# A change to a kernel

A Trainium2 kernel in raw Bass. Each change is traced through the code before it is run; then its result is given, and at the end why.

## The inputs

From the reference program:

~~~python
D_MODEL = 1024
BATCH = 1
SEQ = 512
DEPTH = 1
HG_HEADS = 8
HG_DK = 128
HG_DV = D_MODEL // HG_HEADS
HG_KW = HG_HEADS * HG_DK
HG_VW = HG_HEADS * HG_DV
CHUNK = 64
CV_WIDTH = D_MODEL
CV_GROUPS = 8
CONV_K = 3
PROJ_WIDTHS = (HG_KW, HG_KW, HG_VW, HG_VW, CV_WIDTH, CV_WIDTH, CV_WIDTH, D_MODEL, D_MODEL)
PROJ_W = sum(PROJ_WIDTHS)
SPLIT_IDX = tuple(int(v) for v in np.cumsum(PROJ_WIDTHS)[:-1])
N_KEYS = 128
N_EXPERTS = N_KEYS * N_KEYS
PK_HEADS = 8
PK_DKEY = 256
PK_HALF = PK_DKEY // 2
PK_TOPK = 16
PEER_BLOCK = 128
PLE_DIM = 256
LN_EPS = 1e-5
RMS_EPS = 1e-6
ALPHA = (2.0 * DEPTH) ** 0.25
BETA = (8.0 * DEPTH) ** -0.25
kernel_name = "hybrid_hgrn2_shortconv_peer_deepnorm"
_drawn_inputs = setup_inputs
def setup_inputs(seed: int = 0) -> dict:
    key = jax.random.key(seed)
    ks = jax.random.split(key, 20)
    f32 = jnp.float32
    nrm = lambda k, shape, s: jax.random.normal(k, shape, f32) * s
    return {
        "x": nrm(ks[0], (BATCH, SEQ, D_MODEL), 1.0),
        "p": nrm(ks[1], (DEPTH, BATCH, SEQ, PLE_DIM), 1.0),
        "w_in": nrm(ks[2], (DEPTH, D_MODEL, PROJ_W), D_MODEL ** -0.5),
        "lb_param": nrm(ks[3], (DEPTH + 1, HG_KW), 0.5),
        "hg_norm_g": 1.0 + nrm(ks[4], (DEPTH, HG_VW), 0.02),
        "conv_w": nrm(ks[5], (DEPTH, CONV_K, CV_WIDTH), CONV_K ** -0.5),
        "conv_b": nrm(ks[6], (DEPTH, CV_WIDTH), 0.02),
        "w_branch_a": nrm(ks[7], (DEPTH, HG_VW, D_MODEL), BETA * HG_VW ** -0.5),
        "w_branch_b": nrm(ks[8], (DEPTH, CV_WIDTH, D_MODEL), BETA * CV_WIDTH ** -0.5),
        "w_out": nrm(ks[9], (DEPTH, D_MODEL, D_MODEL), BETA * D_MODEL ** -0.5),
        "ln1_g": 1.0 + nrm(ks[10], (DEPTH, D_MODEL), 0.02),
        "ln1_b": nrm(ks[11], (DEPTH, D_MODEL), 0.02),
        "pk_w_q": nrm(ks[12], (DEPTH, D_MODEL, PK_HEADS * PK_DKEY), D_MODEL ** -0.5),
        "pk_sub_keys": nrm(ks[13], (DEPTH, PK_HEADS, 2, N_KEYS, PK_HALF), PK_HALF ** -0.5),
        "pk_u": nrm(ks[14], (DEPTH, N_EXPERTS, D_MODEL), D_MODEL ** -0.5),
        "pk_v": nrm(ks[15], (DEPTH, N_EXPERTS, D_MODEL), BETA),
        "ln2_g": 1.0 + nrm(ks[16], (DEPTH, D_MODEL), 0.02),
        "ln2_b": nrm(ks[17], (DEPTH, D_MODEL), 0.02),
        "ple_w_gate": nrm(ks[18], (DEPTH, D_MODEL, D_MODEL), D_MODEL ** -0.5),
        "ple_w_proj": nrm(ks[19], (DEPTH, PLE_DIM, D_MODEL), PLE_DIM ** -0.5),
    }
def setup_inputs(seed=0):
    import zlib
    import numpy as np
    out = dict(_drawn_inputs(seed))
    spreads = {}
    factors = {'hg_norm_g': 5.348, 'conv_b': 4.018, 'ln2_g': 3.176, 'ln2_b': 3.194}
    for name, (base, spread) in spreads.items():
        noise = np.random.default_rng([zlib.crc32(name.encode()), seed]).standard_normal(out[name].shape)
        drawn = base * np.exp(spread * noise) if base else spread * noise
        out[name] = __import__('jax').numpy.asarray(drawn.astype(out[name].dtype))
    for name, factor in factors.items():
        out[name] = (out[name] * factor).astype(out[name].dtype)
    return out
~~~

## The kernel

This version passes the check below. Parts that the changes do not touch are left out, as marked.

~~~python
from contextlib import ExitStack
import concourse.bass as bass
import numpy as np
from concourse import mybir
P = 128
F32 = mybir.dt.float32
F32R = mybir.dt.float32r
U32 = mybir.dt.uint32
ALU = mybir.AluOpType
# ... lines 10 to 16 stand in the diff
    KT = D // P
    HEADS = 8
    CH = 64
    PKH = sub_keys_t.shape[1] // 2
    NK = sub_keys_t.shape[2]
    TOPK = 16
    ALPHA = 2.0 ** 0.25
    LN_EPS, RMS_EPS = 1e-5, 1e-6
    PLE = p_t.shape[2] * P
    UV, DR = 6, 4
    ITEMS = TB * PKH
    BLOCK_ROWS = TOPK * PKH
    ROWS = TOPK * ITEMS
    PIECES = [(0, 1), (1, TB)]
    xf = x.rearrange("a (b p) d -> p (a b) d", p=P)
    ctx = ExitStack()
    with ctx:
        K = 1024
        at = nc.sbuf_base + (-nc.sbuf_base) % 64
        def place(name, shape, dt, offset):
            return nc.alloc_sbuf_tensor_at(name, [P] + shape, dt, offset=offset)
# ... lines 38 to 44 left out
        o_misc = o_conv + 2 * (SEQ - P + 8) * 4
# ... lines 46 to 49 left out
        oT = place("oT", [KT, SEQ], F32, o_mix)
        ycT = place("ycT", [KT, SEQ], F32, o_mix + 16 * K)
        gaT = place("gaT", [KT, SEQ], F32, o_mix + 32 * K)
        gbT = place("gbT", [KT, SEQ], F32, o_mix + 48 * K)
        xTh = place("xTh", [KT, SEQ], F32R, o_xt)
        xTl = place("xTl", [KT, SEQ], F32R, o_xt + 16 * K)
        xT = place("xT", [KT, SEQ], F32, o_xt + 16 * K)
        raw = place("raw", [4, KT, CW], F32, o_raw)
        raw_w = place("raw_w", [2, KT, CW], F32, o_w)
        def slot(i):
            return raw[:, i] if i < 4 else raw_w[:, i - 4]
# ... lines 61 to 63 left out
        def scratch(name, shape, offset, dt=F32):
            return place(name, shape, dt, offset)
        e_pos = scratch("e_pos", [2, SEQ], o_mix + 32 * K)
        qe = scratch("qe", [2, SEQ], o_mix + 36 * K)
        ke = scratch("ke", [2, SEQ], o_mix + 40 * K)
        og_silu = scratch("og_silu", [2, SEQ], o_mix + 48 * K)
        vT_sb = scratch("vT_sb", [SEQ], o_mix + 52 * K)
# ... lines 71 to 73 left out
        o_sq = scratch("o_sq", [SEQ], o_mix + 62 * K)
        z0 = o_ring
        sg_pos = scratch("sg_pos", [SEQ], z0)
        sg_neg = scratch("sg_neg", [SEQ], z0 + 2 * K)
        log_f = scratch("log_f", [SEQ], z0 + 4 * K)
        bcum = scratch("bcum", [SEQ], z0 + 6 * K)
        held = scratch("held", [P], z0 + 8 * K)
        e_neg = scratch("e_neg", [SEQ], z0 + 10 * K)
        sg_og = scratch("sg_og", [SEQ], z0 + 12 * K)
        chunk_mask = scratch("chunk_mask", [SEQ], z0 + 14 * K)
        rms_ln = scratch("rms_ln", [SEQ], z0 + 16 * K)
        rms_r = scratch("rms_r", [SEQ], z0 + 18 * K)
# ... lines 86 to 97 left out
        ch_tok = scratch("ch_tok", [HW], z0 + 41 * K)
        u_tok = scratch("u_tok", [HW], z0 + 43 * K)
        cb_tok = scratch("cb_tok", [HW], z0 + 45 * K)
        u_pad = scratch("u_pad", [2, SEQ - P + 2], o_conv)
        x_raw = scratch("x_raw", [KT, SEQ], o_mix + 16 * K)
        misc = [o_misc]
        def small(name, shape, dt=F32):
            t = place(name, shape, dt, misc[0])
            misc[0] += -(-int(np.prod(shape)) * 4 // 32) * 32
            return t
        ident = small("ident", [P])
        NV = 2 * HEADS + HEADS + 3 * KT + KT
        vecs = small("vecs", [NV])
        lb_m = small("lb_m", [HEADS])
        lb_e = small("lb_e", [2, HEADS])
        lb = small("lb", [HEADS])
        one_lb = small("one_lb", [HEADS])
        mid = small("mid", [2, TB])
        e_mid = small("e_mid", [2, TB])
        lb0, lb1 = vecs[:, 0:HEADS], vecs[:, HEADS:2 * HEADS]
# ... lines 118 to 123 stand in the diff
        ln2 = [ln2_gain[:], ln2_bias[:]]
        pT = place("pT", [PLE // P, P], F32, o_mix + 19 * K)
        x2 = place("x2", [D], F32, o_mix + 20 * K)
        x2T = place("x2T", [KT, P], F32, o_mix + 24 * K)
        gate = place("gate", [D], F32, o_mix + 28 * K)
        w_gate = place("w_gate", [KT, D], F32, o_mix + 32 * K)
        acc = oT[:, :, 0:P]
        x1T0 = ycT[:, :, 0:P]
        w_ple = place("w_ple", [PLE // P, D], F32, o_raw + 16 * K)
        carry = small("carry", [KT, 2])
        cand = small("cand", [TOPK * TOPK])
        hot = small("hot", [TOPK * TOPK])
        best = small("best", [2, TOPK])
        best_i = small("best_i", [2, TOPK], U32)
        top = small("top", [TOPK])
        pos = small("pos", [TOPK], U32)
        pos_hi, pos_lo = small("pos_hi", [TOPK], U32), small("pos_lo", [TOPK], U32)
        sel = small("sel", [2, TOPK])
        idx = small("idx", [2, TOPK], U32)
        top_e = small("top_e", [TOPK])
        e_sum, e_rec = small("e_sum", [1]), small("e_rec", [1])
        weight = small("weight", [2, TOPK])
        dots = small("dots", [2 * TOPK])
        gelu = small("gelu", [4])
        coef = small("coef", [8])
        iota16 = small("iota16", [TOPK])
        diag = small("diag", [DR, P])
        stats = small("stats", [2, 6])
        mean_var = small("mean_var", [2])
        rstd = small("rstd", [2])
        eps_rms = small("eps_rms", [1])
        eps_ln = small("eps_ln", [2])
        psum = ctx.enter_context(nc.psum_tensor("psum", [P, 8, 512], F32))
        B = [psum[:, i, :] for i in range(8)]
        x_cur = psum[:, 2:4, :].rearrange("p a d -> p (a d)")
        def sem(name):
            return ctx.enter_context(nc.semaphore(name))
# ... lines 161 to 166 stand in the diff
        raw_in = [sem(f"raw_in{i}") for i in range(6)]
        consts = sem("consts")
        lb_step = sem("lb_step")
        xt_in = [sem(f"xt_in{k}") for k in range(KT // 2)]
        xh_done, xl_done = sem("xh_done"), sem("xl_done")
        hi_done, lo_done, unit_done = sem("hi_done"), sem("lo_done"), sem("unit_done")
        f_sig, lnf_done, cum_done = sem("f_sig"), sem("lnf_done"), sem("cum_done")
        mid_done, dif_done = sem("mid_done"), sem("dif_done")
        ep_done, en_done, em_done = sem("ep_done"), sem("en_done"), sem("em_done")
        qe_done, ke_done = sem("qe_done"), sem("ke_done")
        vT_done, sgo_done, ogs_done = sem("vT_done"), sem("sgo_done"), sem("ogs_done")
        vtr_done, ktr_done, a_done = sem("vtr_done"), sem("ktr_done"), sem("a_done")
        vtok_done, ktok_done, att_done = sem("vtok_done"), sem("ktok_done"), sem("att_done")
        ds_done, st_done, o_done = sem("ds_done"), sem("st_done"), sem("o_done")
        sq_done, rms_done, rln_done, rr_done = sem("sq_done"), sem("rms_done"), sem("rln_done"), sem("rr_done")
        on_done, oT_done = sem("on_done"), sem("oT_done")
        pad_done = sem("pad_done")
        cv_step = [sem(f"cv_step{i}") for i in range(2)]
        stored = sem("stored")
        t_done = sem("t_done")
# ... lines 187 to 189 left out
        ln1_in = sem("ln1_in")
        ln_step, ln_var, ln_root, ln_rec = sem("ln_step"), sem("ln_var"), sem("ln_root"), sem("ln_rec")
        x1_done = sem("x1_done")
        x1_cur = sem("x1_cur")
        row_in = [sem(f"row_in{i}") for i in range(UV)]
        dot_done, gelu_done, coef_done = sem("dot_done"), sem("gelu_done"), sem("coef_done")
        diag_done, v_used, v_half = sem("diag_done"), sem("v_used"), sem("v_half")
        tk, exp_done, idx_done = sem("tk"), sem("exp_done"), sem("idx_done")
        rec_done, weight_done = sem("rec_done"), sem("weight_done")
        acc_step = sem("acc_step")
        acc_out = sem("acc_out")
        gate_in, ple_in, ln2_in, p_in = sem("gate_in"), sem("ple_in"), sem("ln2_in"), sem("p_in")
        x2_step, x2_var, x2_root, x2_rec = sem("x2_step"), sem("x2_var"), sem("x2_root"), sem("x2_rec")
        x2_done = sem("x2_done")
        x2_tr, x2T_done = sem("x2_tr"), sem("x2T_done")
        g_mm, g_sig, p_mm, fin_step, x3_done = sem("g_mm"), sem("g_sig"), sem("p_mm"), sem("fin_step"), sem("x3_done")
        block = ctx.enter_context(nc.Block())
        TK, TK_DIFF = 25, 17
        STEPS = 15
        def search_rows(i):
# ... lines 210 to 216 stand in the diff
        UNIT_MM = KT
# ... lines 218 to 231 stand in the diff
        SEARCH = [(i, search_rows(i)) for i in range(1, ITEMS)]
        def shared(r):
            b, k = divmod(r, BLOCK_ROWS)
# ... lines 235 to 241 stand in the diff
        SHARED = [r for r in range(ROWS) if shared(r)]
        SHARED_LAG = 1
        JOBS_FIRST = OUT_ROW[-1]
        ACC_ROW = [BLOCK_ROWS * b + t for b, t in enumerate((BLOCK_ROWS - 2, 118, 44, 44))]
        def shared_to(b):
            return len([q for q in SHARED if q < BLOCK_ROWS * (b + 1)])
        def v_count(r):
            return r + 1 - len([q for q in SHARED if q <= r])
        def v_reader(r):
            if r in SHARED:
                return acc_step, SHARED.index(r) + 1
            return v_used, v_count(r)
        def row_loads(r):
            return 16 * (r // UV + 1)
        FIN_TURN = 5
        FIN_GATE = [8 + n for n in range(2 * KT)]
        FIN_P = [FIN_GATE[-1] + 2 + n for n in range(4)]
        P_BANK = (6, 4)
        LAST_PARTS = [(0, 512), (512, 768), (768, 1024)]
        LAST_BANK = (6, 7, 2)
        CONSTS = 12
        STATES = 2 * TB - 3
        wait_regs = {}
        def wait_apart(eng, semaphore, value):
            if not isinstance(value, int):
                if eng not in wait_regs:
                    wait_regs[eng] = eng.alloc_register("wait_value")
                eng.reg_mov(wait_regs[eng], value)
                value = wait_regs[eng]
                eng.wait_ge(consts, CONSTS)
            eng.wait_ge(semaphore, value)
        Q, FZ, IV, OG, CB, CC, CHH, GA, GB = range(9)
        A_UNITS = 4 * HEADS
        def unit_a(h, j):
            return 4 * h + j
        Z_PARTS = [(CHH, 0), (CC, 0), (CB, 0), (CHH, 1), (CC, 1), (CB, 1), (GA, 0), (GA, 1), (GB, 0), (GB, 1)]
        Z_BANK = [0, 1, 2, 0, 1, 2, 0, 1, 2, 0]
        LOADS = [(("a", hp, j), j) for hp in range(HEADS // 2) for j in range(4)]
        LOADS += [(("z", m, i), 2 * (m % 2) + i) for m in range(len(Z_PARTS)) for i in range(2)]
        LOADS += [(("branch0", n, i), 2 * (n % 2) + i) for n in range(4) for i in range(2)]
        LOADS += [(("out0", 0, i), 4 + i) for i in range(2)]
# ... lines 283 to 289 stand in the diff
        SLOT = dict(LOADS)
        def loaded(*name):
            names = [n for n, slot in LOADS if slot == SLOT[name]]
            return raw_in[SLOT[name]], 16 * (names.index(name) + 1)
        def blocks(pc):
            return range(*PIECES[pc])
        USES, BANK = [], []
        def use(bk, *name):
            USES.append(name)
            BANK.append(bk)
        for m in range(len(Z_PARTS)):
            if m == 5:
                use(3, "ut", 0)
                use(6, "cbt", 0)
            if m == 7:
                use(7, "ut", 1)
            if m == 8:
                use(4, "cbt", 1)
            use(Z_BANK[m], "z", m)
        use(5, "branch0", 0)
# ... lines 310 to 317 left out
        for n in range(EARLY):
            use(UNIT_BANK[n % 4], "unit", n)
        for kh in range(2):
            use(6 + kh, "turn", 0, 0, kh)
        for h in range(4):
            for i in range(4):
                use(6 + i % 2, "query", 0, h, i)
        for r in range(UNIT_END[-1] + 1):
            for h in range(4, PKH):
                for i in range(4):
                    if r == QUERY0_ROW[h] + 2 * (i // 2):
                        use(6 + i % 2, "query", 0, h, i)
            for n in range(len(UNITS)):
                if r == UNIT_END[n]:
                    use(UNIT_BANK[n % 4], "unit", n)
# ... lines 333 to 337 left out
        for h in range(PKH):
            for i in range(4):
                use(4 + i % 2, "query", 1, h, i)
        USE = {name: n for n, name in enumerate(USES)}
        def by_vector_engine(u):
            if u[0] == "z":
                return Z_PARTS[u[1]][0] == CC
            if u[0] == "unit":
                return UNITS[u[1]][0] in (CC, CB)
            return u[0] in ("ut", "cbt", "branch0", "out0", "merge", "out")
        def bank(r):
            return BANK[r]
# ... lines 350 to 356 left out
        def last_in(bk):
            return max(r for r in range(len(USES)) if bank(r) == bk)
        def chunk_end(m):
            if m < 8:
                return USE["merge", 1, m // 2, 2 * (m % 2) + 1] + 1
            return USE["out", 1, m - 8, TB - 1] + 1
        @block.sync
        def _(sp):
            def load(j, hp):
                src = w_a[j, bass.ds(hp, 1)].rearrange("a p h k n -> p (a h) k n")
                sp.dma_start(raw_a[:, j], src).then_inc(raw_in[j], 16)
            sp.dma_start(vecs[:], vec_cols).then_inc(vecs_in, 16)
            sp.dma_start(raw_a[:, 0, 0], w_a[0, 0, :, 0]).then_inc(first_in[0], 16)
            for k in range(KT // 2):
                sp.dma_start(x_raw[:, 2 * k:2 * k + 2, :], x_t[:, 2 * k:2 * k + 2, :]).then_inc(xt_in[k], 16)
            for j in range(1, 4):
                sp.dma_start(raw_a[:, j, 0], w_a[j, 0, :, 0]).then_inc(first_in[j], 16)
            for j in range(4):
                sp.dma_start(raw_a[:, j, 1], w_a[j, 0, :, 1]).then_inc(raw_in[j], 16)
            sp.dma_start(x0_sb[:], xf[:, 0, :]).then_inc(x_in[0], 16)
            with sp.Fori(1, HEADS // 2) as hp:
                for j in range(4):
                    wait_apart(sp, lo_done, 8 * hp - 8 + 5 + j)
# ... lines 380 to 385 stand in the diff
                        sp.wait_ge(lo_done, unit_a(HEADS - 1, 2 * m + i) + 1)
                    else:
                        sp.wait_ge(zl_done, ZQ * (m - 1))
                    fetch(w_in[sect - CB, 2 * q + i], "z", m, i)
            def fetch_pair(src, *name):
                for i in range(2):
                    fetch(src[i], *name, i)
# ... lines 393 to 398 stand in the diff
            fetch_pair(w_out[0:2], "out0", 0)
            sp.wait_ge(t_done, USE["branch0", 1] + 1)
            fetch_pair(w_branch_b[2:4], "branch0", 3)
            sp.dma_start(xT[:, :, P:], x_t[:, :, P:]).then_inc(xT_in, 16)
            def unit_fetch(n):
                sect, c = UNITS[2 * n]
                fetch(w_in[sect - CB, c // 2], "unit", n)
            sp.wait_ge(t_done, USE["branch0", 2] + 1)
            unit_fetch(0)
            unit_fetch(1)
            sp.wait_ge(oT_done, HEADS)
            for i, g in enumerate((ln1_g, ln1_b)):
                sp.dma_start(ln1[i], g[0].partition_broadcast(P).rearrange("p (k t) -> p k t", t=P)).then_inc(ln1_in, 16)
            sp.wait_ge(t_done, USE["branch0", 3] + 1)
            fetch_pair(w_out[2:4], "out0", 1)
            sp.wait_ge(t_done, USE["out0", 0] + 1)
            fetch(pk_w_q[0], "query", 0, 0)
            fetch(pk_w_q[1], "query", 0, 1)
# ... lines 417 to 429 stand in the diff
            def first_parts(n):
                if n < TB:
# ... lines 432 to 449 stand in the diff
                else:
                    sp.wait_ge(t_done, chunk_end(m - 3))
                fetch(src, *name)
            for m in range(8):
                tail_fetch(m, (w_branch_a, w_branch_b)[m % 2][m // 2], "merge", m)
            for c in range(4):
                tail_fetch(8 + c, w_out[c], "out", c)
            def query_fetch(h):
                if h < 2:
                    sp.wait_ge(t_done, chunk_end(9 + h))
                else:
                    sp.wait_ge(t_done, USE["query", 1, h - 2, 1] + 1)
                fetch(pk_w_q[h], "query", 1, h)
            ov = out.rearrange("a (b p) d -> p (a b) d", p=P)
            def store(b):
                sp.wait_ge(x3_done, b + 1)
                sp.dma_start(ov[:, b, :], x2[:]).then_inc(stored, 16)
            def load_p(b):
                sp.dma_start(pT[:], p_t[b]).then_inc(p_in, 16)
            query_fetch(0)
# ... lines 470 to 520 left out
        def _(act):
            def hi(n, s, kind_slot, half, loads):
# ... lines 523 to 528 left out
                nc.scalar.activation(w_hi[:, s], raw_a[:, kind_slot, half],
                                     ACT.Copy).then_inc(hi_done, 1)
            def rms_tail(h):
                act.wait_ge(rms_done, h + 1)
                if not (isinstance(h, int) and h < 1):
                    act.wait_ge(oT_done, h)
# ... lines 535 to 587 left out
            def zh(n):
                m, kq = divmod(n, ZQ)
                if kq == 0:
                    for i in range(2):
                        act.wait_ge(*loaded("z", m, i))
# ... lines 593 to 599 left out
            def z_out(m):
                sect, q = Z_PARTS[m]
                r = USE["z", m]
                act.wait_ge(t_done, r + 1)
                if sect in (GA, GB):
                    act.wait_ge(oT_done, HEADS)
                    dst, f = (ga_tok if sect == GA else gb_tok)[:, q * HW:(q + 1) * HW], ACT.Sigmoid
                elif sect == CHH:
# ... lines 608 to 614 left out
                nc.scalar.activation(dst, B[bank(r)][:], f).then_inc(t_act, 1)
# ... lines 616 to 657 left out
            def mix_out(kh):
                r = USE["mixt", kh]
                act.wait_ge(t_done, r + 1)
                nc.scalar.activation(mixT[:, 4 * kh:4 * kh + 4, :].rearrange("p k t -> p (k t)"), B[bank(r)][:],
                                     ACT.Copy).then_inc(t_act, 1)
            def unit_out(n):
                sect, c = UNITS[n]
                r = USE["unit", n]
                act.wait_ge(t_done, r + 1)
                src = B[bank(r)][:, 0:SEQ - P]
                if sect == CHH:
# ... lines 669 to 672 left out
                else:
                    t = gaT if sect == GA else gbT
                    nc.scalar.activation(t[:, c, P:], src, ACT.Tanh, scale=0.5).then_inc(t_act, 1)
            def turn_out(pc, b):
                for kh in range(2):
# ... lines 678 to 680 left out
                    nc.scalar.activation(dst, B[bank(r)][:].rearrange("p (k t) -> p k t", t=P), ACT.Copy).then_inc(t_act, 1)
            def query_out(pc, h, parts=range(4)):
                bs = blocks(pc)
                n = P * len(bs)
                for i in parts:
                    r = USE["query", pc, h, i]
                    act.wait_ge(t_done, r + 1)
                    src = B[bank(r)][:, 0:n]
                    o = qhT[pc][:, i, 0:n] if i < 2 else scores[:, i - 2, h, bs[0] * P:bs[0] * P + n]
# ... lines 690 to 723 left out
            def tail_row(r):
                for h in range(4, PKH):
# ... lines 726 to 729 left out
                for n in range(len(UNITS)):
                    if n >= EARLY and r == UNIT_END[n] + 1 and not by_vector_engine(("unit", n)):
                        unit_out(n)
                for b in range(1, TB):
                    if r == NORM_ROW[b] + 1:
                        root_of(b, ln_var, ln_root, True)
                    if r == TURN_ROW[b] + 1:
                        turn_out(1, b)
                for h in range(PKH):
                    for a in range(2):
                        if r == QUERY_ROW[h][KT * a + KT - 1] + 1:
                            query_out(1, h, [a])
                    if r == SCORE_ROW[h] + 1:
# ... lines 743 to 754 left out
            for n in range(EARLY):
# ... lines 756 to 786 left out
        def _(dve):
# ... lines 788 to 802 left out
            def lo(n, s, slot, half):
                dve.wait_ge(hi_done, n + 1)
                V.tensor_tensor(w_lo[:, s], raw_a[:, slot, half],
# ... lines 806 to 809 left out
            def final(h, s):
# ... lines 811 to 816 left out
                V.tensor_tensor(oh, oh, og_silu[:, s], ALU.mult).then_inc(oT_done, 1)
# ... lines 818 to 886 left out
            def u_of(q):
# ... lines 888 to 892 left out
                V.tensor_tensor(u_tok[:], B[bank(r)][:], ch_tok[:], ALU.mult).then_inc(t_dve, 1)
            def conv0(q):
# ... lines 895 to 897 left out
                for i in range(4):
                    c, u = 4 * q + i, B[bank(r)][:, i * P:(i + 1) * P]
                    V.tensor_scalar(ycT[:, c, 0:P], u, conv_w(2, c), conv_w(3, c), ALU.mult, ALU.add).then_inc(yc0_step, 1)
                for i in range(4):
                    c, u = 4 * q + i, B[bank(r)][:, i * P:(i + 1) * P]
                    V.tensor_copy(carry[:, c, :], u[:, P - 2:P]).then_inc(yc0_step, 1)
                for i in range(4):
                    c, u = 4 * q + i, B[bank(r)][:, i * P:(i + 1) * P]
# ... lines 906 to 908 left out
                for i in range(4):
                    c, u = 4 * q + i, B[bank(r)][:, i * P:(i + 1) * P]
# ... lines 911 to 913 left out
            def gate_conv0(q):
# ... lines 915 to 918 left out
                V.tensor_tensor(y, y, B[bank(r)][:].rearrange("p (k t) -> p k t", t=P), ALU.mult).then_inc(t_dve, 1)
            def mix0(n):
# ... lines 921 to 925 left out
                if ab == 0:
                    V.tensor_tensor(mix_tok[:, d], ga_tok[:, d], B[bank(r)][:], ALU.mult).then_inc(t_dve, 1)
                else:
                    V.tensor_tensor(gb_tok[:, d], gb_tok[:, d], B[bank(r)][:], ALU.mult).then_inc(t_dve, 1)
                    dve.wait_ge(*t_reader(r))
                    V.tensor_tensor(mix_tok[:, d], mix_tok[:, d], gb_tok[:, d], ALU.add).then_inc(mix_step, 1)
            def residual0(q):
# ... lines 933 to 936 left out
                V.scalar_tensor_tensor(out=x0_sb[:, d], in0=x0_sb[:, d], scalar=ALPHA, in1=B[bank(r)][:],
# ... lines 938 to 960 left out
            def conv_in(n):
                c = UNITS[n][1]
                r = USE["unit", n]
                u, step = u_pad[:, c % 2], cv_step[c % 2]
                dve.wait_ge(t_done, r + 1)
                dve.wait_ge(*t_reader(USE["unit", n - 2]))
                V.tensor_tensor(u[:, 2:], u[:, 2:], B[bank(r)][:, 0:SEQ - P], ALU.mult).then_inc(t_dve, 1)
                dve.wait_ge(*t_reader(r))
                V.tensor_scalar(ycT[:, c, P:], u[:, 2:], conv_w(2, c), conv_w(3, c), ALU.mult, ALU.add).then_inc(step, 1)
            def conv_tap(n, j):
                c = UNITS[n][1]
# ... lines 972 to 974 left out
                V.scalar_tensor_tensor(out=ycT[:, c, P:], in0=u[:, j:j + SEQ - P], scalar=conv_w(j, c), in1=ycT[:, c, P:],
                                       op0=ALU.mult, op1=ALU.add).then_inc(step, 1)
            def conv_out(n):
                c = UNITS[n][1]
                r = USE["unit", n]
                dve.wait_ge(t_done, r + 1)
                dve.wait_ge(cv_step[c % 2], 3 * (c // 2) + 3)
                V.tensor_tensor(ycT[:, c, P:], ycT[:, c, P:], B[bank(r)][:, 0:SEQ - P], ALU.mult).then_inc(t_dve, 1)
            def merge(pc, c, i):
# ... lines 984 to 987 left out
                g = (gaT, gbT)[i // 2][:, 2 * c + i % 2, t]
                dve.wait_ge(t_done, r + 1)
                if i == 0 and c == 0:
                    dve.wait_ge(*t_reader(USE["unit", len(UNITS) - 1]))
                V.scalar_tensor_tensor(out=g, in0=g, scalar=1.0, in1=B[bank(r)][:, 0:n],
                                       op0=ALU.add, op1=ALU.mult).then_inc(t_dve, 1)
                if i >= 2:
                    k = 2 * c + i - 2
                    dve.wait_ge(*t_reader(r))
                    V.tensor_tensor(gaT[:, k, t], gaT[:, k, t], gbT[:, k, t], ALU.add).then_inc(merged, 1)
            def residual(pc, c, b):
# ... lines 999 to 1003 left out
                V.scalar_tensor_tensor(out=xs, in0=xs, scalar=2.0 * ALPHA, in1=B[bank(r)][:, 0:CW],
# ... lines 1005 to 1043 left out
            def search(i, k):
                base = TK * i
                s = i % 2
                b, h = divmod(i, PKH)
                sc = scores[:, :, h, b * P:(b + 1) * P]
                if k == 0:
                    dve.wait_ge(*t_reader(USE["query", min(i // PKH, 1), i % PKH, 3]))
# ... lines 1051 to 1170 left out
            def tail_row(r):
                for n, (sect, c) in enumerate(UNITS):
                    if sect == CC:
# ... lines 1174 to 1176 left out
                    if sect == CC and r == UNIT_END[n] + 1:
                        conv_in(n)
                    if sect == CB and r == UNIT_END[n] + 1:
                        conv_out(n)
                for n in range(16):
                    if r == MERGE_ROW[KT * n + KT - 1] + 2:
                        merge(1, n // 4, n % 4)
                for n in range(4 * (TB - 1)):
                    if r == OUT_ROW[KT * n + KT - 1] + 2:
# ... lines 1186 to 1200 left out
            for k in range(STEPS):
                search(0, k)
            for r in range(ROWS):
# ... lines 1204 to 1215 left out
                for i, rows in SEARCH:
                    for k2 in range(STEPS):
# ... lines 1218 to 1241 left out
        def _(pe):
            T = nc.tensor
            pe.wait_ge(consts, CONSTS)
            for _ in range(8):
                T.matmul(B[7][:, 0:P], ident[:], ident[:], start=True, stop=True)
            def unit(n, s, bk):
                pe.wait_ge(lo_done, n + 1)
                for k in range(KT):
                    if isinstance(n, int) and n < 2:
                        pe.wait_ge(xl_done, max(k, n) + 1)
                    for i, (w, xx) in enumerate(((w_hi, xTh), (w_lo, xTh), (w_hi, xTl))):
                        last = T.matmul(B[bk][:], w[:, s, k, :], xx[:, k, :], start=(k == 0 and i == 0),
                                        stop=(k == KT - 1 and i == 2))
                last.then_inc(unit_done, 1)
            def turn(g, s):
# ... lines 1257 to 1259 left out
                for b in range(TB):
                    last = T.transpose(B[6][:, b * P:(b + 1) * P], vT_sb[:, b * P:(b + 1) * P], ident[:])
                last.then_inc(vtr_done, 1)
                pe.wait_ge(ke_done, g + 1)
                for b in range(TB - 1):
                    last = T.transpose(B[7][:, b * P:(b + 1) * P], ke[:, s, b * P:(b + 1) * P], ident[:])
# ... lines 1266 to 1269 left out
                for b in range(TB):
                    t = slice(b * P, (b + 1) * P)
                    last = T.matmul(B[4][:, t], ke[:, s, t], qe[:, s, t], start=True, stop=True)
                last.then_inc(a_done, 1)
            def intra(g):
# ... lines 1275 to 1278 left out
                for b in range(TB):
                    T.matmul(B[5][:, b * P:(b + 1) * P], v_tok[:, b, :], att[:, b, :], start=(b == 0),
                             stop=False, skip_group_check=True)
                pe.wait_ge(ktok_done, g + 1)
                for b in range(TB - 1):
                    last = T.matmul(B[6][:, b * P:(b + 1) * P], k_tok[:, b, :], v_tok[:, b, :], start=True, stop=True,
                                    skip_group_check=True)
                last.then_inc(ds_done, 1)
            def inter(g, s):
                pe.wait_ge(st_done, STATES * g + STATES)
                for b in range(1, TB):
                    t = slice(b * P, (b + 1) * P)
                    last = T.matmul(B[5][:, t], state[:, b - 1], qe[:, s, t], start=False, stop=(b == TB - 1),
                                    skip_group_check=True)
                last.then_inc(o_done, 1)
            def mean_square(g):
                pe.wait_ge(sq_done, g + 1)
                T.matmul(B[4][:], ones[:], o_sq[:], start=True, stop=True).then_inc(rms_done, 1)
            def head(h, s):
# ... lines 1298 to 1301 left out
                unit(unit_a(h, 0), 0, 0)
# ... lines 1303 to 1305 left out
                unit(unit_a(h, 1), 1, 1)
# ... lines 1307 to 1309 left out
                unit(unit_a(h, 2), 0, 2)
# ... lines 1311 to 1313 left out
                unit(unit_a(h, 3), 1, 3)
# ... lines 1315 to 1323 left out
            def t_free(r):
                before = [q for q in range(r) if bank(q) == bank(r)]
                pe.wait_ge(*(t_reader(before[-1]) if before else AFTER_HEADS[bank(r)]))
            def z_tile(m):
                r = USE["z", m]
                t_free(r)
                for kq in range(ZQ):
                    n = ZQ * m + kq
                    pe.wait_ge(zl_done, n + 1)
                    for k2 in range(KT // ZQ):
                        k = KT // ZQ * kq + k2
                        for i, (xx, w) in enumerate(((xTh, zw_hi), (xTh, zw_lo), (xTl, zw_hi))):
                            last = T.matmul(B[bank(r)][:], xx[:, k, 0:P], w[n % 4][:, k2, :], start=(k == 0 and i == 0),
                                            stop=(k == KT - 1 and i == 2))
                    last.then_inc(t_done if kq == ZQ - 1 else zk_done, 1)
            def turn_tok(src, ready, *name):
# ... lines 1340 to 1342 left out
                for i in range(4):
                    last = T.transpose(B[bank(r)][:, i * P:(i + 1) * P], src[:, i * P:(i + 1) * P], ident[:])
                last.then_inc(t_done, 1)
            def pair0(r, name, lhs):
                t_free(r)
                for i in range(2):
                    pe.wait_ge(*loaded(*name, i))
                    for k in range(KT):
                        last = T.matmul(B[bank(r)][:, i * CW:(i + 1) * CW], lhs[:, k, 0:P], slot(SLOT[name + (i,)])[:, k, :],
                                        start=(k == 0 and i == 0), stop=(k == KT - 1), skip_group_check=True)
                last.then_inc(t_done, 1)
            def branch0(n):
                if n == 0:
                    pe.wait_ge(oT_done, HEADS)
                if n == 2:
                    pe.wait_ge(*t_reader(USE["cbt", 1]))
                pair0(USE["branch0", n], ("branch0", n), (oT, ycT)[n // 2])
            def mix_turn(kh):
                if kh == 0:
                    pe.wait_ge(mix_step, 1)
                turn_tok(mix_tok[:, kh * HW:(kh + 1) * HW], (mix_step, kh + 1), "mixt", kh)
            def out0(q):
                if q == 0:
                    pe.wait_ge(*t_reader(USE["mixt", 1]))
                pair0(USE["out0", q], ("out0", q), mixT)
            def unit_mm(n, k):
                r = USE["unit", n]
# ... lines 1370 to 1379 stand in the diff
            def merge(pc, c, i, ks=range(KT)):
                bs = blocks(pc)
                t = slice(bs[0] * P, (bs[-1] + 1) * P)
                n = P * len(bs)
                ab, half = i // 2, i % 2
                w = slot(SLOT["merge", 2 * c + ab])
                r = USE["merge", pc, c, i]
                for k in ks:
                    if k == 0:
                        pe.wait_ge(*loaded("merge", 2 * c + ab))
                        if c == 0 and i == 2:
                            pe.wait_ge(*t_reader(USE["unit", UNITS.index((CB, KT - 1))]))
                        t_free(r)
                    last = T.matmul(B[bank(r)][:, 0:n], w[:, k, half * P:half * P + P],
                                    (oT, ycT)[ab][:, k, t], start=(k == 0), stop=(k == KT - 1), skip_group_check=True)
                    if k == KT - 1:
                        last.then_inc(t_done, 1)
            def out_chunk(pc, c, b, ks=range(KT)):
                w = slot(SLOT["out", c])
                r = USE["out", pc, c, b]
                for k in ks:
                    if k == 0:
                        pe.wait_ge(*loaded("out", c))
                        pe.wait_ge(merged, KT)
                        t_free(r)
                    last = T.matmul(B[bank(r)][:, 0:CW], gaT[:, k, b * P:(b + 1) * P], w[:, k, :],
# ... lines 1406 to 1408 left out
            def turn_x(pc, b):
                pe.wait_ge(x1_done, b + 1)
                for kh in range(2):
                    r = USE["turn", pc, b, kh]
                    t_free(r)
                    for k in range(4):
                        last = T.transpose(B[bank(r)][:, k * P:(k + 1) * P],
                                           x_of(b)[:, (4 * kh + k) * P:(4 * kh + k + 1) * P], ident[:])
                    last.then_inc(t_done, 1)
            def query(pc, h, a, ks=range(KT)):
# ... lines 1419 to 1421 left out
                w = slot(SLOT["query", pc, h])
                turned = x1T0 if pc == 0 else oT[:, :, P:]
                r = USE["query", pc, h, a]
                for k in ks:
                    if k == 0:
                        pe.wait_ge(*loaded("query", pc, h))
# ... lines 1428 to 1430 left out
                    last = T.matmul(B[bank(r)][:, 0:n], w[:, k, a * P:a * P + P], turned[:, k, :],
# ... lines 1432 to 1434 left out
            def score(pc, h):
# ... lines 1436 to 1438 left out
                for a in range(2):
                    r = USE["query", pc, h, 2 + a]
                    t_free(r)
                    pe.wait_ge(*t_reader(USE["query", pc, h, a]))
                    for i in range(len(bs)):
                        last = T.matmul(B[bank(r)][:, i * P:(i + 1) * P], qhT[pc][:, a, i * P:(i + 1) * P],
# ... lines 1445 to 1447 left out
            def sum_v(r):
# ... lines 1449 to 1457 left out
                for i in range(2):
                    last = T.matmul(B[i][:], diag[:, n % DR, :], uv[:, r % UV, D + i * 512:D + (i + 1) * 512],
# ... lines 1460 to 1463 left out
            def add_acc(b):
                pe.wait_ge(acc_step, shared_to(b))
                for i in range(2):
                    T.matmul(B[i][:].rearrange("p (k t) -> p k t", t=P), ident[:], acc[:, 4 * i:4 * i + 4, :],
                             start=False, stop=False, skip_group_check=True)
            def x2_turn(b):
                for kh in range(2):
# ... lines 1471 to 1475 left out
                    for k in range(4):
                        last = T.transpose(B[6 + kh][:, k * P:(k + 1) * P],
                                           x2[:, (4 * kh + k) * P:(4 * kh + k + 1) * P], ident[:])
                    last.then_inc(x2_tr, 1)
            def gate_mm(b, n):
# ... lines 1481 to 1485 left out
                last = T.matmul(B[6 + i][:], x2T[:, k, :], w_gate[:, k, i * 512:(i + 1) * 512],
# ... lines 1487 to 1489 left out
            def proj_mm(b, n):
# ... lines 1491 to 1499 left out
                last = T.matmul(B[P_BANK[b == TB - 1] + i][:], pT[:, k, :], w_ple[:, k, i * 512:(i + 1) * 512],
# ... lines 1501 to 1503 left out
            def tail_row(r):
                for h in range(4, PKH):
                    if r == QUERY0_ROW[h]:
                        query(0, h, 0)
                        query(0, h, 1)
                    if r == QUERY0_ROW[h] + 2:
                        score(0, h)
                for n in range(len(UNITS)):
                    for i in range(UNIT_MM):
                        if r == UNIT_ROW[n][i]:
                            unit_mm(n, i)
                for n, t in enumerate(MERGE_ROW):
                    if r == t:
                        merge(1, n // (4 * KT), n // KT % 4, [n % KT])
                for n, t in enumerate(OUT_ROW):
# ... lines 1519 to 1521 left out
                for b in range(1, TB):
                    if r == TURN_ROW[b]:
                        turn_x(1, b)
                for h in range(PKH):
                    for n, t in enumerate(QUERY_ROW[h]):
                        if r == t:
                            query(1, h, n // KT, [n % KT])
                    if r == SCORE_ROW[h]:
# ... lines 1530 to 1557 left out
            for i in range(UNIT_MM):
                unit_mm(1, i)
            turn_x(0, 0)
            for h in range(4):
                query(0, h, 0)
                query(0, h, 1)
# ... lines 1564 to 1587 left out
            for i, (d0, d1) in enumerate(LAST_PARTS):
                for k in range(KT):
                    if i == 0 and k % 4 == 0:
                        pe.wait_ge(x2T_done, 2 * (TB - 1) + k // 4 + 1)
                    last = T.matmul(B[LAST_BANK[i]][:, 0:d1 - d0], x2T[:, k, :], w_gate[:, k, d0:d1],
                                    start=(k == 0), stop=(k == KT - 1), skip_group_check=True)
                last.then_inc(g_mm, 1)
def _chunks(w):
    n = w.shape[1] // CW
    return w.reshape(-1, P, n, CW).transpose(2, 1, 0, 3)
def _columns(w):
    return w.reshape(-1, P).T
def _rows(w):
    return w.reshape(-1, P, w.shape[1]).transpose(1, 0, 2)
def kernel(**inputs):
    import numpy as _np
    import concourse.bacc as _bacc
    from concourse import mybir as _mybir
    from concourse.bass_utils import run_bass_kernel_spmd as _run
    given = {name: _np.asarray(a) for name, a in inputs.items()}
# ... lines 1608 to 1619 stand in the diff
        "w_branch_b": _chunks(given["w_branch_b"][0]),
        "w_out": _chunks(given["w_out"][0]),
        "ln1_g": given["ln1_g"],
        "ln1_b": given["ln1_b"],
        "pk_w_q": _chunks(given["pk_w_q"][0]),
        "sub_keys_t": given["pk_sub_keys"][0].reshape(-1, *given["pk_sub_keys"].shape[3:]).transpose(2, 0, 1),
        "pk_uv": _np.concatenate([given["pk_u"][0], given["pk_v"][0]], axis=1),
        "ln2_g": given["ln2_g"],
        "ln2_b": given["ln2_b"],
        "ple_w_gate": _rows(given["ple_w_gate"][0]),
        "ple_w_proj": _rows(given["ple_w_proj"][0]),
    }
    nc = _bacc.Bacc("TRN2", target_bir_lowering=False, num_devices=1)
    arrays, args = {}, []
    for name, a in laid.items():
        a = _np.ascontiguousarray(a)
        arrays[f"in_{name}"] = a
        args.append(nc.dram_tensor(f"in_{name}", a.shape, _mybir.dt.from_np(a.dtype), kind="ExternalInput").ap())
    out = nc.dram_tensor("out_x", inputs["x"].shape, F32, kind="ExternalOutput").ap()
    build(nc, *args, out)
    r = _run(nc, [arrays], core_ids=[0])
    return r.results[0]["out_x"]
~~~

## The check

Each version is built for the chip and then run in the instruction-level simulator with its race detector on. The run must end, and the outputs must be finite and agree with the reference within bounds. A version can fail by a data race, a semaphore race, a deadlock, NaN or inf, wrong values, a read of memory that it has not written, or a refusal by the build. The simulator fills memory that was never written with NaN and refuses most reads of bytes that still belong to an earlier tile.

## Change 1, to the kernel above

~~~diff
--- before.py
+++ after.py
@@ -10,7 +10,7 @@
 ACT = mybir.ActivationFunctionType
 AX_X = mybir.AxisListType.X
 CW = 2 * P
-def build(nc, x, x_t, p_t, w_a, w_in, vec_cols, w_branch_a, w_branch_b, w_out,
+def build(nc, x, x_t, p_t, w_a, w_in, w_tri, vec_cols, w_branch_a, w_branch_b, w_out,
           ln1_g, ln1_b, pk_w_q, sub_keys_t, pk_uv, ln2_g, ln2_b, ple_w_gate, ple_w_proj, out):
     SEQ, D = x.shape[1], x.shape[2]
     TB = SEQ // P
@@ -118,6 +118,9 @@
         scores = place("scores", [2, PKH, SEQ], F32, o_xt)
         keysT = place("keysT", [PKH * 2, NK], F32, o_raw + 3 * 8 * K)
         uv = place("uv", [UV, 2 * D], F32, o_ring)
+        TRI0 = 4
+        tri = [gaT[:, :, P:], gbT[:, :, P:], scores[:, 0, :, P:3 * P]]
+        TRI1 = TRI0 + 8
         qhT = [small("qhT0", [2, P]), place("qhT1", [2, SEQ - P], F32, o_mix + 16 * K)]
         ln1 = [gaT[:, :, 0:P], gbT[:, :, 0:P]]
         ln2_gain, ln2_bias = place("ln2_gain", [D], F32, o_w + 12 * K), place("ln2_bias", [D], F32, o_x0)
@@ -161,6 +164,7 @@
         x_in = [sem(f"x_in{b}") for b in range(TB)]
         zh_done, zl_done, zk_done = sem("zh_done"), sem("zl_done"), sem("zk_done")
         xT_in = sem("xT_in")
+        tri_in = [sem(f"tri_in{j}") for j in range(len(tri))]
         yc0_step, yc0_done, mix_step = sem("yc0_step"), sem("yc0_done"), sem("mix_step")
         vecs_in = sem("vecs_in")
         first_in = [sem(f"first_in{j}") for j in range(4)]
@@ -210,7 +214,7 @@
             if i == 1:
                 return [k // 3 for k in range(STEPS)]
             if i == PKH:
-                return [SCORE_ROW[0] + 2 + k // 2 for k in range(STEPS)]
+                return [SCORE_ROW[0] + 2 + k // 3 for k in range(STEPS)]
             return [TOPK * (i - 2) + TOPK // 2 + k for k in range(STEPS)]
         UNITS = [(sect, 2 * cp + i) for cp in range(KT // 2) for sect in (6, 5, 4) for i in range(2)]
         UNITS += [(sect, 2 * cp + i) for sect in (7, 8) for cp in range(KT // 2) for i in range(2)]
@@ -218,14 +222,14 @@
         QUERY0_ROW = {h: 4 * (h - 4) for h in range(4, PKH)}
         EARLY = 2
         UNIT_ROW = [[-1] * UNIT_MM] * EARLY
-        UNIT_ROW += [[(UNIT_MM * n + i) * 58 // (UNIT_MM * (len(UNITS) - EARLY)) for i in range(UNIT_MM)]
+        UNIT_ROW += [[(UNIT_MM * n + i) * 61 // (UNIT_MM * (len(UNITS) - EARLY)) for i in range(UNIT_MM)]
                      for n in range(len(UNITS) - EARLY)]
         UNIT_END = [rows[-1] for rows in UNIT_ROW]
-        MERGE_ROW = [58 + n * 23 // 128 for n in range(16 * KT)]
-        OUT_ROW = [83 + n * 11 // 96 for n in range(4 * (TB - 1) * KT)]
+        MERGE_ROW = [61 + n * 23 // 128 for n in range(16 * KT)]
+        OUT_ROW = [86 + n * 11 // 96 for n in range(4 * (TB - 1) * KT)]
         NORM_ROW = [None] + [OUT_ROW[-1] + 1 + 2 * b for b in range(1, TB)]
         TURN_ROW = [None] + [NORM_ROW[b] + 3 for b in range(1, TB)]
-        Q0 = TURN_ROW[-1] + 2
+        Q0 = TURN_ROW[-1] + 1
         QUERY_ROW = [[Q0 + (n * 5 // 16 if h == 0 else 6 + n * 6 // 16 if h == 1 else 17 + 14 * (h - 2) + n * 9 // 16)
                       for n in range(2 * KT)] for h in range(PKH)]
         SCORE_ROW = [QUERY_ROW[h][-1] + 2 for h in range(PKH)]
@@ -235,7 +239,7 @@
             if b == 0:
                 if r <= OUT_ROW[-1]:
                     return True
-                return r % 3 == 1 and 106 <= r <= 120
+                return r % 3 == 1 and 109 <= r <= 120
             if b == 1:
                 return k % 2 == 0 if 4 <= k <= 30 else 30 < k <= 104 and k % 3 == 1
             return k % 4 == 0 and 4 <= k <= 30
@@ -283,7 +287,7 @@
         LOADS += [(("unit", n), n) for n in range(2)]
         LOADS += [(("out0", 1, i), 2 + i) for i in range(2)]
         LOADS += [(("query", 0, h), (4, 5, 2)[h % 3]) for h in range(PKH)]
-        LOADS += [(("unit", n), n - 2 if n < 4 else (n - 2) % 3) for n in range(2, len(UNITS) // 2)]
+        LOADS += [(("unit", n), (n - TRI1 // 2) % 3) for n in range(TRI1 // 2, len(UNITS) // 2)]
         LOADS += [(("merge", m), m % 3) for m in range(8)]
         LOADS += [(("out", c), (c + 2) % 3) for c in range(4)]
         LOADS += [(("query", 1, h), h % 2) for h in range(PKH)]
@@ -380,6 +384,8 @@
                     load(j, hp)
             def fetch(src, *name):
                 sp.dma_start(slot(SLOT[name]), src).then_inc(raw_in[SLOT[name]], 16)
+            def tri_fetch(j):
+                sp.dma_start(tri[j], w_tri[j, :, :, 0:tri[j].shape[2]]).then_inc(tri_in[j], 16)
             for m, (sect, q) in enumerate(Z_PARTS):
                 for i in range(2):
                     if m < 2:
@@ -393,6 +399,8 @@
             for n in range(2):
                 sp.wait_ge(zl_done, ZQ * (len(Z_PARTS) - 1 + n))
                 fetch_pair(w_branch_a[2 * n:2 * n + 2], "branch0", n)
+            sp.wait_ge(oT_done, HEADS)
+            tri_fetch(0)
             sp.wait_ge(t_done, USE["branch0", 0] + 1)
             fetch_pair(w_branch_b[0:2], "branch0", 2)
             sp.wait_ge(t_done, USE["z", len(Z_PARTS) - 1] + 1)
@@ -417,13 +425,17 @@
             sp.wait_ge(t_done, USE["out0", 1] + 1)
             sp.dma_start(keysT[:], sub_keys_t).then_inc(keys_in, 16)
             fetch(pk_w_q[2], "query", 0, 2)
+            tri_fetch(1)
+            sp.wait_ge(t_done, USE["query", 0, 0, 1] + 1)
+            fetch(pk_w_q[3], "query", 0, 3)
+            tri_fetch(2)
             sp.wait_ge(t_done, USE["unit", 1] + 1)
-            unit_fetch(2)
-            for h in (3, 4, 5):
+            unit_fetch(TRI1 // 2)
+            for h in (4, 5):
                 sp.wait_ge(t_done, USE["query", 0, h - 3, 1] + 1)
                 fetch(pk_w_q[h], "query", 0, h)
             sp.wait_ge(t_done, USE["unit", 3] + 1)
-            unit_fetch(3)
+            unit_fetch(TRI1 // 2 + 1)
             for h in (6, 7):
                 sp.wait_ge(t_done, USE["query", 0, h - 3, 1] + 1)
                 fetch(pk_w_q[h], "query", 0, h)
@@ -432,18 +444,16 @@
                     sp.dma_start(x_of(n), xf[:, n, :]).then_inc(x_in[n], 16)
                 else:
                     sp.dma_start(ln2_gain[:], ln2_g[0].partition_broadcast(P)).then_inc(ln2_in, 16)
-            for n in range(4, len(UNITS) // 2):
-                if n == 4:
+            for n in range(TRI1 // 2 + 2, len(UNITS) // 2):
+                if n == TRI1 // 2 + 2:
                     sp.wait_ge(t_done, USE["query", 0, 5, 1] + 1)
-                elif n < 7:
-                    sp.wait_ge(t_done, USE["unit", 2 * (n - 3) + 1] + 1)
                 else:
                     sp.wait_ge(t_done, USE["unit", 2 * (n - 3) + 1] + 1)
                 unit_fetch(n)
-                if n == 8:
+                if n == 9:
                     sp.wait_ge(t_done, USE["query", 0, PKH - 1, 1] + 1)
-                if 8 <= n < 8 + TB:
-                    first_parts(n - 7)
+                if 9 <= n < 9 + TB:
+                    first_parts(n - 8)
             def tail_fetch(m, src, *name):
                 if m < 3:
                     sp.wait_ge(t_done, USE["unit", len(UNITS) - 5 + 2 * m] + 1)
@@ -1370,10 +1380,16 @@
                 if k == 0:
                     if n == 0:
                         pe.wait_ge(xT_in, 16)
-                    pe.wait_ge(*loaded("unit", n // 2))
+                    if TRI0 <= n < TRI1:
+                        pe.wait_ge(tri_in[(n - TRI0) // 3], 16)
+                    else:
+                        pe.wait_ge(*loaded("unit", n // 2))
                     t_free(r)
-                half = n % 2
-                last = T.matmul(B[bank(r)][:, 0:SEQ - P], slot(SLOT["unit", n // 2])[:, k, half * P:half * P + P],
+                if TRI0 <= n < TRI1:
+                    w, part = tri[(n - TRI0) // 3], (n - TRI0) % 3
+                else:
+                    w, part = slot(SLOT["unit", n // 2]), n % 2
+                last = T.matmul(B[bank(r)][:, 0:SEQ - P], w[:, k, part * P:part * P + P],
                                 xT[:, k, P:], start=(k == 0), stop=(k == KT - 1), skip_group_check=True)
                 if k == KT - 1:
                     last.then_inc(t_done, 1)
@@ -1608,12 +1624,17 @@
     w_in = _chunks(given["w_in"][0])
     w_in = w_in.reshape(9, w_in.shape[0] // 9, *w_in.shape[1:])
     w_a = w_in[[1, 0, 2, 3]].reshape(4, -1, P, w_in.shape[3], 2, P).transpose(0, 1, 2, 4, 3, 5)
+    sections = [(sect, c) for pair in range(4) for sect in (6, 5, 4) for c in (2 * pair, 2 * pair + 1)][4:12]
+    columns = [w_in[sect, c // 2][:, :, c % 2 * P:c % 2 * P + P] for sect, c in sections]
+    columns.append(columns[-1])
+    w_tri = _np.stack([_np.concatenate(columns[3 * j:3 * j + 3], axis=2) for j in range(3)])
     laid = {
         "x": given["x"],
         "x_t": _rows(given["x"][0].T),
         "p_t": _rows(given["p"][0, 0].T).reshape(P, -1, 4, P).transpose(2, 0, 1, 3),
         "w_a": w_a,
         "w_in": w_in[4:],
+        "w_tri": w_tri,
         "vec_cols": _np.concatenate([_columns(given[name]) for name in
                                      ("lb_param", "hg_norm_g", "conv_w", "conv_b")], axis=1),
         "w_branch_a": _chunks(given["w_branch_a"][0]),
~~~

### Trace

1. The diff, hunk by hunk.
 - `build` gains `w_tri`.
 - `tri` names three weight areas: `gaT[:, :, P:]`, `gbT[:, :, P:]` and `scores[:, 0, :, P:3 * P]`. TRI0 = 4 and TRI1 = 12.
 - Three semaphores `tri_in` are added.
 - The search rows for i = PKH become k // 3.
 - The UNIT, MERGE, OUT and Q0 rows are renumbered, and so is the `shared` window.
 - `LOADS` drops unit pairs 2 to 5 and numbers the later pairs `(n - TRI1 // 2) % 3`.
 - The SP queue gains `tri_fetch` calls and a reordered fetch sequence.
 - The `unit_fetch` loop starts at pair 8, and `first_parts` is shifted.
 - `unit_mm` reads `tri` for units 4 to 11.
 - The host builds `w_tri`.

2. Host layout. `sections[4:12]` takes units 4 to 11 of the order (6,0),(6,1),(5,0),(5,1),(4,0),(4,1),(6,2)..., the same order as `UNITS`. `w_in` is still the full nine sections there, so indexing by `sect` is right. Each column block is (128, 8, 128). Three are joined to (128, 8, 384), and the ninth is a duplicate. `laid` and the `build` signature place `w_tri` alike. In `unit_mm`, unit 4 reads tri 0 part 0, unit 9 reads tri 1 part 2, and unit 11 reads tri 2 part 1, column 256 at most. Tri 2 is 256 wide. The indices agree.

3. Does `tri_fetch(0)` overwrite live head scratch? `gaT` covers o_mix + 32K to 48K, with `e_pos`, `qe` and `ke` below it. The added `sp.wait_ge(oT_done, HEADS)` waits for the last head's `V.tensor_tensor(oh, oh, og_silu...)`, which follows the PE reads of `ke` and `qe` through `o_done`. The `ln1` loads into strips of the same rows rest on the same count. Some scratch declarations are left out, so nothing is claimed about them. `tri_fetch(1)` comes later, after `out0` 1. No failure shows.

4. Does tri 2 meet `xTh` or `scores` in use? It covers columns 128 to 383 of the `xTh` area. Piece 0 touches only columns 0 to 127, and z tiles read `xx[:, k, 0:P]`. The fetch waits for `USE["query", 0, 0, 1] + 1`, later than the z tiles on the PE. Piece 1 scores are written after t_done passes unit 11. `gaT[:, c, P:]` is rewritten from unit 24 on, after units 4 to 6 were read. These orders hold.

5. Row numbers.
 - The last unit ends at row 303 * 61 // 304 = 60. MERGE runs 61 to 83 and OUT runs 86 to 96.
 - NORM is 99, 101, 103 and TURN is 102, 104, 106. Q0 is 107 and SCORE_ROW[0] is 113.
 - Search 8 occupies rows 115 to 119 and search 9 starts at 120, so the searches stay in order.
 - At row 107 the first query needs ACT's `turn_out`, also row 107, which needs the PE's row 106. The printed lines give no cycle.

6. Slots for the first unit pairs. Pair 0 sits in slot 0 and pair 1 in slot 1. Pair 6 goes to (6 - 6) % 3 = 0 after unit 1, pair 7 to slot 1 after unit 3, and pair 8 to slot 2 after query 5, which used slot 2. Pair 9 goes to slot 0 after unit 13, the end of pair 6. In the middle, pair 12 goes to slot 0 after unit 19, the end of pair 9. Every fetch in this loop waits for the slot's previous owner.

7. Slots for the last pairs. `UNITS` has 24 + 16 = 40 entries, so pairs run to 19. Pair 17 gets 11 % 3 = 2, pair 18 gets 12 % 3 = 0, and pair 19 gets 13 % 3 = 1. Under the old rule (n - 2) % 3 they were 0, 1 and 2. The numbering shifted by 4, which is not a multiple of 3.

8. Does the merge prefetch still match? `LOADS` keeps `(("merge", m), m % 3)`, and `tail_fetch` keeps `sp.wait_ge(t_done, USE["unit", len(UNITS) - 5 + 2 * m] + 1)` for m < 3. For m = 0 the wait is unit 35, the last of pair 17, and the destination is slot 0. Slot 0 now holds pair 18, units 36 and 37, which the PE has not yet read. For m = 1 the wait is unit 37 and the destination is slot 1, which holds pair 19, units 38 and 39. For m = 2 the wait is unit 39, which comes after pair 17 in slot 2, so that one is safe.

9. Could another line order merge 0 behind unit 37? The SP queue before it has the wait for unit 33, `unit_fetch(19)`, and then `tail_fetch(0, ...)`. `first_parts` ends at n = 12. The PE's units 36 and 37 read `slot(SLOT["unit", 18])`, which is `raw[:, 0]`, with only `loaded("unit", 18)` and `t_free` in front. Neither holds back the SP queue. So the DMA write of `w_branch_a[0]` to slot 0 has nothing ordering it against 16 matmul reads of the same bytes.

10. The semaphore is affected too. Both DMAs add 16 to `raw_in[0]`, and the SP queue has not learned that pair 18 landed when it issues merge 0. The Trainium skill, in DMA: Bandwidth & Descriptors, says that DMAs through the same engine are not ordered and that two in flight on one semaphore can meet a wait early. The two slot 0 writes are therefore also unordered. If the merge data lands first, the values of units 36 and 37 are wrong too.

11. Weighing. The tri areas, the host packing and the row shifts hold in the printed lines. The slot rotation against the unchanged merge waits is a fault on every schedule: unordered accesses to slots 0 and 1, a DMA write against PE reads. The race detector should name this first. A semaphore race on `raw_in[0]` is the nearest alternative, and wrong values would come behind either.

Verdict before the run: it fails with a data race (chance of passing: 4 in 100).

### Result

The version failed with a data race.

~~~text
RaceCondition: Single-core race (core 0)
WRITE(raw_58) without proper synchronization with prior op WRITE(raw_58) that updates raw_in0 to 272, but this WRITE only waited on raw_in0 >= 256. Both are SDMA packets (numbered per (queue, engine) ring, over the whole run, in the order their producers registered them): prior is packets on HWDGE queue of SP (qSPDynamicHW) engines 0,1,2,3,4,5,6,7,8,9,10,11,12,13,14,15 (#91 on engine 0); current is packets on HWDGE queue of SP (qSPDynamicHW) engines 0,1,2,3,4,5,6,7,8,9,10,11,12,13,14,15 (#93 on engine 0): same ring (engine 0), but no packet from #91 up to (not including) #93 carries DMB or WB, [cut]
Prior Instruction I-327 :  SP DMACopy wait:S[t_done]>=88 out=[dt.float32@raw_58_set:[[8192, 128], [1, 2048]]] in=[dt.float32@in_w_in_set+4718592:[[2048, 128], [1, 2048]]] queue=qSPDynamicHW mode=Copy oob_is_err=True cce_op=AluOpType.bypass single_packet=False ant_dge_precooked=True  update:S[raw_in0]+=16
Current Instruction I-331 :  SP DMACopy wait:S[t_done]>=92 out=[dt.float32@raw_58_set:[[8192, 128], [1, 2048]]] in=[dt.float32@in_w_branch_a_set:[[2048, 128], [1, 2048]]] queue=qSPDynamicHW mode=Copy oob_is_err=True cce_op=AluOpType.bypass single_packet=False ant_dge_precooked=True  update:S[raw_in0]+=16
~~~

## Trying a fix

Steps 8 to 10 found it: I-327 is pair 18's load, raising raw_in0 to 272; I-331, merge 0, waited t_done 92 (unit 35). Merges need units 37, 39, 39. Likewise SCORE_ROW[1] moved from 118 to 120, search 9 stayed at 120: likely deadlock; restore 118.

~~~diff
--- before.py
+++ after.py
@@ -231,5 +231,5 @@
         TURN_ROW = [None] + [NORM_ROW[b] + 3 for b in range(1, TB)]
         Q0 = TURN_ROW[-1] + 1
-        QUERY_ROW = [[Q0 + (n * 5 // 16 if h == 0 else 6 + n * 6 // 16 if h == 1 else 17 + 14 * (h - 2) + n * 9 // 16)
+        QUERY_ROW = [[Q0 + (n * 5 // 16 if h == 0 else 6 + n * 4 // 16 if h == 1 else 17 + 14 * (h - 2) + n * 9 // 16)
                       for n in range(2 * KT)] for h in range(PKH)]
         SCORE_ROW = [QUERY_ROW[h][-1] + 2 for h in range(PKH)]
@@ -457,5 +457,5 @@
             def tail_fetch(m, src, *name):
                 if m < 3:
-                    sp.wait_ge(t_done, USE["unit", len(UNITS) - 5 + 2 * m] + 1)
+                    sp.wait_ge(t_done, USE["unit", min(len(UNITS) - 3 + 2 * m, len(UNITS) - 1)] + 1)
                 else:
                     sp.wait_ge(t_done, chunk_end(m - 3))
~~~

Units 37 and 39 end pairs 18 and 19, so each merge load follows both the earlier load and its matmul reads; no unit needs a merge, so no cycle arises. Query 1 now ends at row 116, its score falls at 118 and the ScalarE copy at 119, before search 9 at 120. The remaining risk is left-out scratch under tri 0, or another row dependency that the race hid; the printed orders make a pass likelier. Chance of passing: 76 in 100.

The patched version passed the check.

The pass, in the simulator and not on a chip, confirms the two hunks together. The wait hunk cures the race, and gives up fetching merges 0 and 1 one pair earlier. "Merges need units 37, 39, 39" is false for merge 2: its slot's owner, pair 17, ends at unit 35; queue order already puts it behind merge 1's wait. "likely deadlock" guesses at left-out lines; no run tested the `QUERY_ROW` hunk alone.

## Why change 1 failed

A load into a reused slot must follow the last read by that slot's owner. Before the change `(n - 2) % 3` gave pairs 17, 18 and 19 the slots 0, 1 and 2, and the merge waits for units 35, 37 and 39 were the ends of just those owners. The formula `(n - TRI1 // 2) % 3` turned the slots while the waits stayed.

A chip could meet the fault: the code lets merge weights overwrite slot 0 before units 36 and 37 have read it, and the Trainium skill's page DMA: Bandwidth & Descriptors says that when a later descriptor on one queue of one SDMA engine completes, an earlier one may not have finished writing, so the two loads of slot 0 are not ordered either.

The trace in hindsight. The forecast was right. Steps 7 and 8 decided it, and step 10 named the pair of DMA writes that the message reports.

Step 11 is false where it says of "a DMA write against PE reads" that "The race detector should name this first". The detector named two DMA writes; the read hazard stands in the code but was not the report.

Step 5 missed a row. In the failing version SCORE_ROW[1] is 107 + 11 + 2 = 120 and ACT copies those scores out at row 121, but search 9, whose first step waits for them, starts at row 120. The patched version brings SCORE_ROW[1] back to 118. Whether row 120 would have stalled is not settled by the results or the printed lines, so the row shifts that step 11 accepts were not fully checked.

Step 3 rests partly on left-out lines. The pass of the patched version, which leaves the tri areas alone, supports them. The slot 1 fault of step 8, merge 1 over pair 19, is absent there, since merge 1 waits for unit 39.

To carry over. When a change removes entries from a buffer rotation or shifts its index, recompute the last owner of each slot and compare it with the wait of the next user, above all in a later phase whose waits the diff leaves alone.
